# A change to a kernel

A Trainium2 kernel in raw Bass. Each change is traced through the code before it is run; then its result is given, and at the end why.

## The inputs

From the reference program:

~~~python
D_MODEL = 1024
BATCH = 1
SEQ = 512
DEPTH = 1
HEAD_DIM = 128
MIX_WIDTH = D_MODEL
GDN_WIDTH = MIX_WIDTH // 2
RET_WIDTH = MIX_WIDTH - GDN_WIDTH
GDN_HEADS = GDN_WIDTH // HEAD_DIM
RET_HEADS = RET_WIDTH // HEAD_DIM
SHORT_CONV = 4
FFN_CONV = 3
D_FF = ((8 * D_MODEL // 3 + 255) // 256) * 256
CHUNK = 64
RET_ROPE_BASE = 10000.0
EPS = 1e-6
IN_SPLITS = (GDN_WIDTH, GDN_WIDTH, GDN_WIDTH, GDN_WIDTH, GDN_HEADS, GDN_HEADS,
             RET_WIDTH, RET_WIDTH, RET_WIDTH, RET_WIDTH)
IN_COLS = 4 * GDN_WIDTH + 2 * GDN_HEADS + 4 * RET_WIDTH
DEPTH_2 = 2
N_ATTN_HEADS = 8
HEAD_DIM_2 = D_MODEL // 16
ATTN_DIM = N_ATTN_HEADS * HEAD_DIM_2
Q_BLOCK = 128
FORGET_BIAS_MEAN = 3.0
POOL_WINDOWS = (2, 4, 8, 16)
N_POOL_GROUPS = len(POOL_WINDOWS)
POOL_GROUP_DIM = D_MODEL // 8
POOL_DIM = N_POOL_GROUPS * POOL_GROUP_DIM
EVEN_IN_DIM = 3 * ATTN_DIM + N_ATTN_HEADS + POOL_DIM
EVEN_MIX_DIM = ATTN_DIM + POOL_DIM
CONV_DIM = D_MODEL
CONV_WIDTH = 31
D_FF_2 = 2816
def setup_inputs(seed=0):
    out = dict(first_inputs(seed))
    for name, value in second_inputs(seed + 1).items():
        if name != "x":
            out[name + "_2"] = value
    return out
def setup_inputs(seed=0):
    import zlib
    import numpy as np
    out = dict(_drawn_inputs(seed))
    spreads = {}
    factors = {'gdn_norm_w': 5.494,
     'mlp_norm_w': 3.598,
     'even_q_norm_g_2': 5.637,
     'even_k_norm_g_2': 4.501,
     'odd_dw_b_2': 3.266,
     'odd_ln_b_2': 6.625,
     'ffn_conv_b_2': 3.185}
    for name, (base, spread) in spreads.items():
        noise = np.random.default_rng([zlib.crc32(name.encode()), seed]).standard_normal(out[name].shape)
        drawn = base * np.exp(spread * noise) if base else spread * noise
        out[name] = __import__('jax').numpy.asarray(drawn.astype(out[name].dtype))
    for name, factor in factors.items():
        out[name] = (out[name] * factor).astype(out[name].dtype)
    return out
~~~

## The kernel

This version passes the check below. Parts that the changes do not touch are left out, as marked.

~~~python
from collections import namedtuple
from contextlib import ExitStack
import numpy as np
import concourse.bass as bass
from concourse import mybir
F32 = mybir.dt.float32
F32R = mybir.dt.float32r
ALU = mybir.AluOpType
ACT = mybir.ActivationFunctionType
AX = mybir.AxisListType.X
P = 128
S = 512
D = 1024
DK = D // P
TB = S // P
F_FF = 2816
FC = F_FF // P
HEADS = 4
AH, AD = 8, 64
TAPS_GDN, TAPS_FF, TAPS_DW = 4, 3, 31
# ... lines 21 to 36 left out
COLS = dict(attn_norm=DK, mlp_norm=DK, final_norm=DK, even_norm=DK, odd_norm=DK, ffn_norm0=DK, ffn_norm1=DK,
            ln_g=DK, ln_b=DK, dw_b=DK, pool_scale=len(WINDOWS), gdn_norm=1, q_norm=1, k_norm=1,
            a_log=1, ab_bias=1, b_f=1, gdn_conv=12 * TAPS_GDN, mlp_conv=2 * FC * TAPS_FF,
            ffn_conv0=2 * FC * TAPS_FF, ffn_conv1=2 * FC * TAPS_FF, ffn_bias0=2 * FC, ffn_bias1=2 * FC,
            dw=DK * TAPS_DW)
COL_AT, _at = {}, 0
for _n, _w in COLS.items():
    COL_AT[_n] = _at
    _at += _w
NCOLS = _at
DOWN = (("a", 8), ("b", 8), ("c", 6))
def feed_order(f):
    return [(f"{f}_up", i, BLK) for i in range(2 * FC)] + \
           [(f"{f}_down_{n}", m, w * P) for m in range(DK) for n, w in DOWN]
PIECES = [("w_in", i, BLK) for i in range(32)] + \
         [("out_ret", i, S) for i in range(DK)] + \
         [("out_gdn", i, S) for i in range(DK)] + feed_order("ff_a") + \
         [("even_in", i, BLK) for i in range(16)] + [("out_pool", i, S) for i in range(DK)] + \
         [("out_att", i, S) for i in range(DK)] + feed_order("ff_b") + \
         [("pw1", i, BLK) for i in range(2 * DK)] + [("pw2", i, BLK) for i in range(DK)] + feed_order("ff_c")
EVEN_BLOCKS = (("k", 0), ("q", 0), ("u", 0), ("k", 1), ("q", 1), ("u", 1), ("u", 2), ("k", 2), ("q", 2), ("u", 3), ("k", 3), ("q", 3))
FILL = EVEN_BLOCKS[3:] + (("out", 0), ("out", 1), ("out", 2), None, ("out", 3), ("out", 4), ("out", 5), ("out", 6), ("out", 7))
SLOTTED = len(FILL)
HALVED = FILL.index(None)
STEPS = HEADS * TB
NORMED = {1: 2, 2: 3, 5: 4, 6: 5, 8: 6, 9: 7}
FORGOTTEN = {0: 2, 3: 3, 5: 4, 7: 5, 10: 6, 11: 7}
LATE = {2: 0, 4: 1, 6: 2, 8: 3}
POOLS = {0: 0, 3: 1, 5: 2, 7: 3}
NPIECES = len(PIECES)
PIECE_AT = {(_n, _i): _at for _at, (_n, _i, _w) in enumerate(PIECES)}
NORMS = ("attn_norm", "mlp_norm", "even_norm", "ffn_norm0", "odd_norm", "ffn_norm1")
class Counts:
    def __init__(self):
        self.made, self.met, self.newest = {}, {}, None
    def give(self, sem):
        self.made[sem] = self.made.get(sem, 0) + 1
        self.newest = sem
        return sem
    def own(self, sem):
        return self.made[sem]
    def latest(self):
        return self.newest, self.made[self.newest]
    def due(self, sem, k=1):
        self.met[sem] = self.met.get(sem, 0) + k
        return self.met[sem]
def names(**members):
    return namedtuple("Names", members)(**members)
def packs(ch):
    return WHOLE if ch == DK - 1 else PACKED
GROUPS = 32 + 2 * DK + (2 * FC + DK) + 16 + 2 * DK + (2 * FC + DK) + 3 * DK + (2 * FC + DK)
CONV_AT = GROUPS - (2 * FC + DK) - 3 * DK
ROOT_COUNT = {0: 1, 1: 2, 3: 5, 4: 6, 5: 7}
SMALL = 2 * P
COMMON = 3 * DK * S + RAWS * BLK + 2 * RING * BLK + NCOLS + SMALL + 4 * S + DK + TB + 1
ARENA = 212800 // 4 - COMMON - 24
SEMS = """cols_ready cols_rest consts_ready mix_ready mask_ready decay_ready even_ready out_stored
 hi_ready lo_ready block_done evac eps_ready vec_step act_step
 nh_ready sq_ready nl_ready acc_done stat_done root_done root_stored rcol_ready wfe_ready
 sqb_ready accb_done second_sum
 tap_done conv_done silu_done glu_done ah_ready al_ready
# ... lines 98 to 104 stand in the diff
 f_for_act f_logged f_rows att_squared att_summed att_logged att_root att_scaled
 mixed_ready pooled pool_hi pool_low forget_ready scores_done scored powers weights_ready turned turned_ready
 att_done att_hi att_low
 sigmoid_done first_tap taps_done taps_used pivot_done pivot_ready
 u_chunks u_square u_squared ln_sums ln_done delta_ready variance rstd_ready ln_scaled ln_silu ln_hi ln_low""".split()
def allocate(nc, ctx):
    def sb(name, shape, dt=F32):
        return ctx.enter_context(nc.sbuf_tensor(name, shape, dt))
    consts = sb("consts", [P, SMALL])
    return names(
        res=sb("res", [P, DK, S]), nh=sb("nh", [P, DK, S], F32R), nl=sb("nl", [P, DK, S], F32R),
        raw=sb("raw", [P, RAWS, BLK]), wh=sb("wh", [P, RING, BLK], F32R), wl=sb("wl", [P, RING, BLK], F32R),
        cols=sb("cols", [P, NCOLS]), consts=consts, ones=consts[:, 0:P], ident=consts[:, P:2 * P],
        acc=sb("acc", [P, S]), r=sb("r", [P, S]), sq=sb("sq", [P, 2, S]), wfe=sb("wfe", [P, DK]), rcol=sb("rcol", [P, TB]),
        eps=sb("eps", [P, 1]),
        bank=[ctx.enter_context(nc.psum_tensor(f"bank{i}", [P, S], F32)) for i in range(8)],
        raw_ready=[ctx.enter_context(nc.semaphore(f"raw_ready{i}")) for i in range(RAWS)],
        packed=[ctx.enter_context(nc.semaphore(f"packed{i}")) for i in range(KEPT)],
        shifted=[ctx.enter_context(nc.semaphore(f"shifted{i}")) for i in range(KEPT)],
        row_ready=[ctx.enter_context(nc.semaphore(f"row_ready{i}")) for i in range(2)],
        x_ready=[ctx.enter_context(nc.semaphore(f"x_ready{i}")) for i in range(DK)],
        **{s: ctx.enter_context(nc.semaphore(s)) for s in SEMS})
def col(c, name, k=0, parts=P):
    at = COL_AT[name] + k
    return c.cols[0:parts, at:at + 1]
def odd_blocks(t, lv):
    return t.rearrange("p (b two w) -> p b two w", two=2, w=1 << lv)[:, :, 1, :]
def heads32(t):
    return t.rearrange("p (h n) -> p h n", n=Q)
def heads_view(t):
    return t.rearrange("p (h n) -> p h n", h=HEADS)
def tap_bank(ch):
    return 4 + ch % 2 if ch < DK - 2 else ch - (DK - 2)
def tensor_program(c, m1, ff, m2, cf, e):
    n = Counts()
    bank = c.bank
    held = {}
    at = dict(piece=0, group=0)
    def mm(out, lhsT, rhs, start, stop):
        return e.matmul(out, lhsT, rhs, start=start, stop=stop, skip_group_check=True)
    def split_product(out, wh, wl, xh, xl, start, stop):
        mm(out, wh, xh, start, False)
        mm(out, wh, xl, False, False)
        return mm(out, wl, xh, False, stop)
    def take(j):
        if j in held:
            e.wait_ge(c.evac, held[j] + 1)
        held[j] = at["group"]
        at["group"] += 1
    def vacate(j):
        if j in held:
            e.wait_ge(c.evac, held[j] + 1)
            del held[j]
    def piece(j, xh, xl, ks, first=True, last=True, ready=None, base=0):
        g = at["piece"]
        at["piece"] += 1
        e.wait_ge(c.lo_ready, g + 1)
        for i, k in enumerate(ks):
            if ready is not None:
                e.wait_ge(ready, base + k + 1)
            done = split_product(bank[j][:, :], c.wh[:, g % RING, i * P:(i + 1) * P], c.wl[:, g % RING, i * P:(i + 1) * P],
                                 xh[:, k, :], xl[:, k, :], first and i == 0, last and i == len(ks) - 1)
# ... lines 167 to 194 left out
    def token_pieces(ready=None, base=0, between=None, fn=None):
        for w in range(RING):
# ... lines 197 to 201 left out
            for t in range(TB):
                if w == 0:
                    take(t)
                for k in (2 * w, 2 * w + 1):
                    ts, ws = slice(t * P, (t + 1) * P), slice((k % 2) * S, (k % 2 + 1) * S)
# ... lines 207 to 215 left out
    def feed_forward(i):
# ... lines 217 to 223 left out
        for m in range(DK):
# ... lines 225 to 227 left out
            for p, (_, w) in enumerate(DOWN):
                piece(j, ff.yh, ff.yl, range(k0, k0 + w), first=p == 0, last=p == len(DOWN) - 1,
# ... lines 230 to 233 left out
        piece(j, yh, yl, range(HEADS), ready=ready, base=base)
# ... lines 235 to 242 left out
            token_sums(0)
        if s == 5:
            e.wait_ge(c.mix_ready, 16 * 2)
            e.wait_ge(c.gate_scaled, 1)
            mm(bank[4][0:64, :], m1.gate_sums, m1.ln, True, True).then_inc(n.give(c.gate_summed), 1)
    token_pieces()
    steps = [(h, j) for h in range(HEADS) for j in range(TB)]
    def ret_scores(s):
        h, j = steps[s]
        if s >= 2:
            e.wait_ge(c.ret_weighed, s - 1)
        mm(bank[2 + s % 2][:, 0:S - j * P], m1.rk[:, h, j * P:(j + 1) * P], m1.rq[:, h, j * P:S],
           True, True).then_inc(n.give(c.ret_scored), 1)
    def ret_output(s):
        h, j = steps[s]
        e.wait_ge(c.ret_weighed, s + 1)
        if j == 0 and h >= 2:
            e.wait_ge(c.ret_copied, h - 1)
        mm(bank[4 + h % 2][:, j * P:S], m1.rv[:, j, h * P:(h + 1) * P], m1.pt[:, s % 3, 0:S - j * P],
           j == 0, j == TB - 1).then_inc(n.give(c.ret_done), 1)
    def head_sum(i):
        e.wait_ge(c.head_squared, i + 1)
        if i >= 6:
            e.wait_ge(c.head_logged, i - 5)
        mm(bank[m1.sum_bank[i % 6]][:, :], c.ones[:, :], m1.hsq[i], True, True).then_inc(n.give(c.head_summed), 1)
    for i in range(12):
        j = i % 2 if i else 6
        take(j)
        piece(j, c.nh, c.nl, range(DK))
        if 1 <= i <= 8:
            ret_output(2 * i - 2)
            ret_output(2 * i - 1)
        if i < 8:
            if i == 0:
                vacate(2)
                vacate(3)
                e.wait_ge(c.rope_done, 2 * HEADS)
            ret_scores(2 * i)
            ret_scores(2 * i + 1)
        if i == 1:
            vacate(6)
            e.wait_ge(c.decay_rows, 1)
            for t in range(TB):
                done = e.transpose(bank[6][:, t * 64:(t + 1) * 64], m1.rows[0:64, t * P:(t + 1) * P], c.ident[0:64, 0:64])
            done.then_inc(n.give(c.gcols_done), 1)
        if i == 9:
            e.wait_ge(c.gcols_ready, 1)
            for q in range(4):
                head_sum(q)
        if i == 10:
            e.wait_ge(c.ret_copied, HEADS)
            for q in range(4, 6):
                head_sum(q)
        if i == 11:
            for q in range(6, 12):
                head_sum(q)
    hs = [slice(h * P, (h + 1) * P) for h in range(HEADS)]
    def four(j, fn):
        for h in range(HEADS):
            done = fn(h, bank[j][:, hs[h]])
        return done
# ... lines 304 to 310 stand in the diff
        piece(i % 2, c.nh, c.nl, range(DK))
        if 1 <= i <= TB:
            t, cs = i - 1, slice((i - 1) * P, i * P)
            if t == 0:
                e.wait_ge(c.head_logged, 12)
                e.wait_ge(c.head_scaled, 12)
            four(chunk_bank(t, 0), lambda h, o: e.transpose(o, m1.gk[:, h, cs], c.ident[:, :])).then_inc(n.give(c.chunk_ready), 1)
            four(chunk_bank(t, 1), lambda h, o: mm(o, m1.gk[:, h, cs], m1.gk[:, h, cs], True, True)).then_inc(n.give(c.chunk_ready), 1)
            four(chunk_bank(t, 2), lambda h, o: mm(o, m1.gk[:, h, cs], m1.gq[:, h, cs], True, True)).then_inc(n.give(c.chunk_ready), 1)
            if t == 0:
                e.wait_ge(c.gdn_silu, 12)
            four(chunk_bank(t, 3), lambda h, o: e.transpose(o, m1.gv[:, h, cs], c.ident[:, :])).then_inc(n.give(c.chunk_ready), 1)
    first = at["piece"]
    parts = iter([(i % 2, first + i - 6, k, DK, c.nh, c.nl) for i in (6, 7) for k in range(DK)] +
                 [(m % 2, first + 2 + m, k, HEADS, m1.yrh, m1.yrl) for m in range(DK) for k in range(HEADS)])
    def weights(count):
        for _ in range(count):
            j, g, k, ks, xh, xl = next(parts)
            if k == 0:
                take(j)
                e.wait_ge(c.lo_ready, g + 1)
                at["piece"] = g + 1
            if g == first + 2:
                e.wait_ge(c.ret_low, k + 1)
            ws = slice(k * P, (k + 1) * P)
            done = split_product(bank[j][:, :], c.wh[:, g % RING, ws], c.wl[:, g % RING, ws], xh[:, k, :], xl[:, k, :],
                                 k == 0, k == ks - 1)
            if k == ks - 1:
                done.then_inc(n.give(c.block_done), 1)
    def blocks_of(pair):
        return [(t, h, b, (t % 2) * HEADS + h) for t in (2 * pair, 2 * pair + 1) for h in range(HEADS) for b in range(NB)]
    def turn(lv, pair):
        e.wait_ge(c.level_done, 2 * (lv - 1) + pair + 1)
        for t, h, b, at8 in blocks_of(pair):
            rows, w = slice(b * Q, (b + 1) * Q), (t * HEADS + h) * Q
            done = mm(bank[2 + pair][rows, at8 * Q // 2:(at8 + 1) * Q // 2], m1.M[rows, t, h * P + b * Q:h * P + (b + 1) * Q],
                      odd_blocks(m1.U3[rows, w:w + Q], lv), True, True)
        done.then_inc(n.give(c.z_done), 1)
    def grow(lv, pair):
        e.wait_ge(c.z_ready, 2 * (lv - 1) + pair + 1)
        e.wait_ge(c.T_ready, 2 * (lv - 1) + pair + 1)
        for t, h, b, at8 in blocks_of(pair):
            rows, w, z = slice(b * Q, (b + 1) * Q), (t * HEADS + h) * Q, (t * HEADS + h) * Q // 2
            done = mm(bank[4 + pair][rows, at8 * Q // 2:(at8 + 1) * Q // 2], m1.T3[rows, w:w + Q],
                      m1.Z3[rows, z:z + Q // 2], True, True)
        done.then_inc(n.give(c.grown), 1)
    all16 = [(t, h, slice((t * HEADS + h) * Q, (t * HEADS + h + 1) * Q)) for t in range(TB) for h in range(HEADS)]
    def turn_pairs():
        e.wait_ge(c.level_done, 2 * LEVELS)
        for t, h, w in all16:
            for b in (0, 2):
                done = mm(bank[6][b * Q:(b + 1) * Q, w], m1.M[(b + 1) * Q:(b + 2) * Q, t, h * P + b * Q:h * P + (b + 1) * Q],
                          m1.U3[(b + 1) * Q:(b + 2) * Q, w], True, True)
        done.then_inc(n.give(c.far_done), 1)
    def grow_pairs():
        e.wait_ge(c.T_ready, 2 * LEVELS)
        e.wait_ge(c.far_z, 2)
        for t, h, w in all16:
            for b in (0, 2):
                rows = slice(b * Q, (b + 1) * Q)
                mm(bank[7][rows, w], m1.T3[rows, w], m1.Z5[rows, w], True, True)
            done = mm(bank[7][Q:2 * Q, w], m1.Z5[0:Q, w], m1.T3[0:Q, w], True, True)
        done.then_inc(n.give(c.far_done), 1)
    def turn_halves():
        e.wait_ge(c.far_taken, 9)
        for t in range(TB):
            for h in range(HEADS):
                at8 = (t % 2) * HEADS + h
                done = mm(bank[2 + t // 2][0:2 * Q, at8 * 2 * Q:(at8 + 1) * 2 * Q], m1.M[2 * Q:P, t, h * P:h * P + 2 * Q],
                          m1.U[2 * Q:P, t, h * P + 2 * Q:(h + 1) * P], True, True)
            if t % 2:
                done.then_inc(n.give(c.far_done), 1)
    def grow_halves():
        e.wait_ge(c.far_z, 4)
        for t in range(TB):
            for h in range(HEADS):
                at8, w = (t % 2) * HEADS + h, slice((t * HEADS + h) * 2 * Q, (t * HEADS + h + 1) * 2 * Q)
# ... lines 388 to 394 stand in the diff
        weights(3)
        grow(lv, 0)
        grow(lv, 1)
        weights(3)
    turn_pairs()
    weights(2)
    grow_pairs()
    weights(2)
    turn_halves()
    weights(1)
    grow_halves()
    weights(2)
    e.wait_ge(c.far_taken, 11)
    for t in range(1, TB):
        four(1 + t, lambda h, o: mm(o, m1.kbg[:, t, hs[h]], m1.U[:, t, hs[h]], True, True)).then_inc(n.give(c.nw_done), 1)
    weights(1)
    def chunk_sum(t):
        e.wait_ge(c.o_squared, t + 1)
        if 1 <= t < TB - 1:
            e.wait_ge(c.o_logged, t)
        mm(bank[6 if t == TB - 1 else 7][:, :], c.ones[:, :], m1.osq[t // (TB - 1)], True, True).then_inc(n.give(c.o_summed), 1)
    e.wait_ge(c.nw_ready, TB - 1)
    for t in range(TB):
        if t > 0:
            e.wait_ge(c.state_ready, t)
        for h in range(HEADS):
            o = bank[2][:, hs[h]]
            done = mm(o, m1.U[:, t, hs[h]], m1.vb[:, t, hs[h]], True, t == 0)
            if t > 0:
                done = mm(o, m1.nw[t][:, hs[h]], m1.state[t % 2][:, hs[h]], False, True)
        done.then_inc(n.give(c.u_done), 1)
        weights(2)
        e.wait_ge(c.u_ready, t + 1)
        if t < TB - 1:
            four(3, lambda h, o: mm(o, m1.kd[:, t, hs[h]], m1.u[:, hs[h]], True, True)).then_inc(n.give(c.ds_done), 1)
        if t >= 2:
            e.wait_ge(c.o_used, t - 1)
        for h in range(HEADS):
            o = bank[4 + t % 2][:, hs[h]]
            if t > 0:
                mm(o, m1.state[t % 2][:, hs[h]], m1.qd[:, h, t * P:(t + 1) * P], True, False)
            done = mm(o, m1.u[:, hs[h]], m1.qk[:, t, hs[h]], t == 0, True)
        done.then_inc(n.give(c.o_done), 1)
        if t >= 1:
            chunk_sum(t - 1)
    chunk_sum(TB - 1)
    weights(2 * HEADS)
    e.wait_ge(c.gdn_low, TB)
    for m in range(DK):
        down_slices(m % 2, m1.ygh, m1.ygl)
    feed_forward(1)
    small = dict(read=None)
    def small_product(lhsT, rhs, done, read, j=7):
        if j == 7:
            e.wait_ge(*small["read"])
            small["read"] = read
        else:
            vacate(j)
        mm(bank[j][:, :], lhsT, rhs, True, True).then_inc(n.give(done), 1)
    def att_sum(i, j=7):
        e.wait_ge(c.att_squared, i + 1)
# ... lines 456 to 626 left out
def scalar_program(c, m1, ff, m2, cf, d, e):
    n = Counts()
    bank = c.bank
    at = dict(feed=0, group=0)
    def act(out, in_, func, sem, **kw):
        return e.activation(out, in_, func, **kw).then_inc(n.give(sem), 1)
# ... lines 633 to 635 left out
    def feed():
# ... lines 637 to 644 left out
        act(c.wh[:, s % RING, 0:w], c.raw[:, s % RAWS, 0:w], ACT.Copy, c.hi_ready)
# ... lines 646 to 648 left out
    def root(i):
        e.wait_ge(c.stat_done, n.due(c.stat_done))
        act(c.r[:, :], bank[7][:, :], ACT.Ln, c.act_step, bias=c.eps[:, 0:1], scale=1.0 / D)
        settle()
        act(c.r[:, :], c.r[:, :], ACT.Exp, c.root_done, scale=-0.5)
    def chunk_split(i, k):
# ... lines 655 to 657 left out
        act(c.nh[:, k, :], c.res[:, k, :], ACT.Copy, c.nh_ready, scale=col(c, name, k) if i != 2 else c.wfe[:, k:k + 1])
# ... lines 659 to 661 left out
        if i == 2:
            if k >= 3:
                e.wait_ge(c.accb_done, k - 2)
            act(ff.accb if k == 0 else ff.sqb[k % 2], c.res[:, k, :], ACT.Square, c.sqb_ready, scale=col(c, "final_norm", k))
# ... lines 666 to 674 left out
    def head_root(src, dst, logged, rooted, count, scale):
        for q in range(count):
            act(dst(q), src(q), ACT.Ln, logged, bias=c.eps[:, 0:1], scale=scale)
        settle()
        for q in range(count):
            act(dst(q), dst(q), ACT.Exp, rooted, scale=-0.5)
    def feed_forward(i, conv, bias):
# ... lines 682 to 684 left out
        for b in range(blocks + 2):
            if b < blocks:
# ... lines 687 to 697 left out
                act(ff.conv[:, b % 4, :], ff.pad[:, b % 3, TAPS_FF - 1:], ACT.Identity if bias else ACT.Copy, c.tap_done,
                    scale=col(c, conv, b * TAPS_FF + TAPS_FF - 1), **kw)
# ... lines 700 to 702 left out
            if b % 2 == 1 and b >= 3:
                f = (b - 3) // 2
                e.wait_ge(c.glu_done, glus + f + 1)
                act(ff.yh[:, f, :], ff.conv[:, (2 * f + 1) % 4, :], ACT.Copy, c.ah_ready)
# ... lines 707 to 713 left out
    for k in range(DK):
# ... lines 715 to 717 left out
        act(c.nh[:, k, :], c.res[:, k, :], ACT.Copy, c.nh_ready, scale=col(c, NORMS[0], k))
# ... lines 719 to 735 left out
    act(m1.ln[0:64, :], m1.az[0:64, :], ACT.Exp, c.act_step, scale=-1.0)
# ... lines 737 to 743 left out
    def square_heads(src, first):
        for q in range(4):
            act(m1.hsq[first + q], src[:, q, :], ACT.Square, c.head_squared)
    def roots_of(first, count, scale):
        e.wait_ge(c.head_summed, first + count)
        head_root(lambda q: bank[m1.sum_bank[(first + q) % 6]][:, :], lambda q: m1.hsq[first + q], c.head_logged, c.head_root,
                  count, scale)
    for i in range(12):
        feed()
        group()
        act(m1.g[i // HEADS][:, i % HEADS, :], m1.pad[:, i % 3, TAPS_GDN - 1:TAPS_GDN - 1 + S], ACT.Copy, c.gdn_tap,
            scale=col(c, "gdn_conv", i * TAPS_GDN + TAPS_GDN - 1))
        if i == 2:
            e.wait_ge(c.gcols_done, 1)
            act(m1.gcols[:, :, :].rearrange("p t r -> p (t r)"), bank[6][:, 0:TB * 64], ACT.Copy, c.gcols_ready)
        if i in (3, 5, 7, 9):
            h = (i - 3) // 2
            e.wait_ge(c.ret_done, TB * h + TB)
            act(m1.oret[:, h, :], bank[4 + h % 2][:, :], ACT.Copy, c.ret_copied)
        if i in (3, 5):
            for h in ((0, 1) if i == 3 else (2, 3)):
                e.wait_ge(c.spread_taken, h + 1)
                act(m1.qd[:, h, :], m1.qd[:, h, :], ACT.Exp, c.spread_used)
        if i in (4, 6):
            first = 0 if i == 4 else 2
            e.wait_ge(c.dec_ready, 2 if i == 4 else HEADS + 1)
            for t in range(TB):
                for h in (first, first + 1):
                    act(m1.M[:, t, h * P:(h + 1) * P], m1.M[:, t, h * P:(h + 1) * P], ACT.Exp, c.act_step, scale=-1.0,
                        bias=m1.gcols[:, t, 32 + h:33 + h])
            pair = m1.qk[:, :, first * P:(first + 2) * P]
            act(pair, pair, ACT.Exp, c.act_step)
        if i == 6:
            act(m1.kds[:, :, :], m1.kds[:, :, :], ACT.Exp, c.act_step)
            act(m1.kbgs[:, :, :], m1.kbgs[:, :, :], ACT.Exp, c.act_step)
            act(m1.beta[:, :, :], m1.gcols[:, :, 32:32 + HEADS], ACT.Exp, c.decayed)
        if i == 8:
            square_heads(m1.gk, 0)
        if i in (4, 6):
            silu(i - 2)
        if 1 <= i <= 9 and i not in (3, 5):
            silu(i - 1)
        if i == 9:
            e.preload_act_table_set(ROOTS)
            e.wait_ge(c.ret_copied, HEADS)
            square_heads(m1.oret, 4)
        if i == 10:
            square_heads(m1.gq, 8)
            roots_of(0, 4, 1.0)
        if i == 11:
            roots_of(4, 2, 1.0 / P)
    roots_of(6, 2, 1.0 / P)
    roots_of(8, 4, 1.0)
    feed()
    for q in (9, 10, 11):
        silu(q)
    def ret_high(i):
        e.wait_ge(c.ret_mix, i + 1)
        act(m1.yrh[:, i, :], c.sq[:, i % 2, :], ACT.Copy, c.ret_hi)
    def gate_silu(i):
        group()
        if i < HEADS:
# ... lines 806 to 817 stand in the diff
    T6 = m1.T6.rearrange("p (a n) -> p a n", n=2 * Q)
    small = m1.U3.rearrange("p (a n) -> p a n", n=Q)
    e.wait_ge(c.cleared, 1 + TB)
    e.wait_ge(c.level_done, 2 * LEVELS)
    for b in (2, 3):
        rows = slice(b * Q, (b + 1) * Q)
        act(U16[rows, :, rows], small[rows], ACT.Copy, c.far_taken)
    feed()
    e.wait_ge(c.far_done, 1)
    rows = slice(2 * Q, 3 * Q)
    act(m1.Z5[rows, :], bank[6][rows, :], ACT.Copy, c.far_z)
    for b in (0, 1):
        rows = slice(b * Q, (b + 1) * Q)
        act(U16[rows, :, rows], small[rows], ACT.Copy, c.far_taken)
    e.wait_ge(c.T_ready, 2 * LEVELS)
    for b in (0, 1):
        rows = slice(b * Q, (b + 1) * Q)
        act(T6[rows, :, rows], m1.T3[rows, :].rearrange("p (a n) -> p a n", n=Q), ACT.Copy, c.far_taken)
    feed()
    e.wait_ge(c.far_done, 2)
    act(U16[0:Q, :, Q:2 * Q], bank[7][0:Q, :].rearrange("p (a n) -> p a n", n=Q), ACT.Copy, c.far_taken, scale=-1.0)
    e.wait_ge(c.far_done, 4)
    act(m1.Z6[:, S:2 * S], bank[3][0:2 * Q, :], ACT.Copy, c.far_z)
    e.preload_act_table_set(ROOTS)
    e.wait_ge(c.far_done, 6)
    act(U16[0:2 * Q, 2 * HEADS:, 2 * Q:P], bank[5][0:2 * Q, :].rearrange("p (a n) -> p a n", n=2 * Q), ACT.Copy, c.far_taken,
        scale=-1.0)
    feed()
    at["group"] += 8
    for t in range(1, TB):
        e.wait_ge(c.nw_done, t)
        act(m1.nw[t], bank[1 + t][:, :], ACT.Copy, c.nw_ready, scale=-1.0)
    def o_square(t):
        e.wait_ge(c.o_done, t + 1)
        act(m1.osq[t // (TB - 1)], bank[4 + t % 2][:, :], ACT.Square, c.o_squared)
    def o_root(t):
        e.wait_ge(c.o_summed, t + 1)
        if 1 <= t < TB - 1:
            e.wait_ge(c.o_used, t)
        ort = m1.ort[t // (TB - 1)]
        act(ort, bank[6 if t == TB - 1 else 7][:, :], ACT.Ln, c.o_logged, bias=c.eps[:, 0:1], scale=1.0 / P)
        settle()
        act(ort, ort, ACT.Exp, c.o_rooted, scale=-0.5)
    def o_high(t):
        e.wait_ge(c.o_mix, t + 1)
        act(m1.ygh[:, :, t * P:(t + 1) * P], heads_view(m1.o[t % 2]), ACT.Copy, c.o_hi)
    for t in range(TB):
        e.wait_ge(c.u_done, t + 1)
        act(m1.u, bank[2][:, :], ACT.Copy, c.u_ready)
        if t in (0, 2):
            feed()
        if t == TB - 1:
            o_square(t)
        if t >= 1:
            o_root(t - 1)
        if t < TB - 1:
            o_square(t)
        if t >= 2:
            o_high(t - 2)
    feed()
    o_root(TB - 1)
# ... lines 879 to 888 left out
    def att_root(i, j=7):
        e.wait_ge(c.att_summed, i + 1)
        act(m2.hsq[i % 2], bank[j][:, :], ACT.Ln, c.att_logged, bias=c.eps[:, 0:1], scale=1.0 / AD)
        settle()
        act(m2.hsq[i % 2], m2.hsq[i % 2], ACT.Exp, c.att_root, scale=-0.5)
    def pool_high(g):
        e.wait_ge(c.pooled, g + 1)
        act(m2.yph[:, g, :], bank[7][:, :], ACT.Copy, c.pool_hi, scale=col(c, "pool_scale", g))
    for w in range(RING):
        feed()
        if w == 1:
            e.wait_ge(c.stat_done, n.due(c.stat_done))
            act(m2.r1, bank[7][:, :], ACT.Ln, c.act_step, bias=c.eps[:, 0:1], scale=1.0 / D)
            settle()
            act(m2.q1, m2.r1, ACT.Exp, c.act_step, scale=-1.0)
            act(m2.r1, m2.r1, ACT.Exp, c.root_done, scale=-0.5)
            e.wait_ge(c.stat_done, n.due(c.stat_done))
            e.wait_ge(c.second_sum, 1)
            act(m2.q1, m2.q1, ACT.Ln, c.act_step, bias=c.eps[:, 0:1], scale=1.0 / D)
            settle()
            act(m2.q1, m2.q1, ACT.Exp, c.root_done, scale=-0.5)
    e.wait_ge(c.f_for_act, 1)
    act(m2.ln[0:AH, :], m2.az[0:AH, :], ACT.Exp, c.act_step, scale=-1.0)
# ... lines 912 to 922 left out
    def softmax(s):
        w = (s % TB + 1) * P
        for q in range(2):
            e.wait_ge(c.scored, 2 * s + q + 1)
            act(m2.p[s % 2][q][:, 0:w], m2.s[q][:, 0:w], ACT.Exp, c.powers, scale=-1.0, bias=m2.nmax[:, q:q + 1],
                accum_out=m2.sum[:, q:q + 1])
    def turn(s):
        w = (s % TB + 1) * P
        for q in range(2):
            e.wait_ge(c.turned, 2 * s + q + 1)
            act(m2.pt[s % 2][q][:, 0:w], bank[4 + q][:, 0:w], ACT.Copy, c.turned_ready)
    def pair_high(p):
        e.wait_ge(c.att_done, TB * (p + 1))
        act(m2.yah[:, p, :], bank[6][:, :], ACT.Copy, c.att_hi)
# ... lines 937 to 962 left out
    for ch in range(DK):
# ... lines 964 to 973 left out
        if ch < DK - 1:
            act(cf.y[:, ch % KEPT, :], cf.pad[:, q, TAPS_DW - 1:TAPS_DW - 1 + S], ACT.Identity, c.first_tap,
                scale=col(c, "dw", ch * TAPS_DW + TAPS_DW - 1), bias=col(c, "dw_b", ch))
        else:
            settle()
            act(cf.y[:, ch % KEPT, :], cf.pivot, ACT.Identity, c.first_tap, scale=-1.0, bias=col(c, "dw_b", ch))
        if ch == LAG + 1:
            e.wait_ge(c.pivot_done, 1)
            act(cf.pivot, bank[6][:, :], ACT.Copy, c.pivot_ready, scale=1.0 / P)
# ... lines 983 to 991 left out
    act(cf.mr, bank[6][:, :], ACT.Square, c.delta_ready, scale=1.0 / D)
    act(cf.delta, bank[6][:, :], ACT.Copy, c.delta_ready, scale=1.0 / D)
    e.wait_ge(c.variance, 1)
    act(cf.rstd, cf.rstd, ACT.Ln, c.act_step, bias=c.eps[:, 0:1])
    settle()
    act(cf.rstd, cf.rstd, ACT.Exp, c.rstd_ready, scale=-0.5)
    e.preload_act_table(ACT.Silu)
    for k in range(DK):
        e.wait_ge(c.ln_scaled, k + 1)
        act(cf.t[k % 3], cf.t[k % 3], ACT.Silu, c.ln_silu, bias=col(c, "ln_b", k), scale=col(c, "ln_g", k))
        settle()
        act(cf.yh[:, k, :], cf.t[k % 3], ACT.Copy, c.ln_hi)
# ... lines 1004 to 1012 left out
def vector_program(c, m1, ff, m2, cf, e):
    n = Counts()
    bank = c.bank
    at = dict(feed=0, piece=0)
    def tt(out, a, b, op, sem):
        return e.tensor_tensor(out, a, b, op).then_inc(n.give(sem), 1)
# ... lines 1019 to 1024 left out
    def clear(t, sem=None, value=0.0):
        e.memset(t, value).then_inc(n.give(sem or c.vec_step), 1)
# ... lines 1027 to 1059 left out
    def feed_forward(i, conv, last=False):
# ... lines 1061 to 1065 left out
        for b in range(blocks + 2):
# ... lines 1067 to 1075 left out
            if 1 <= b <= blocks:
# ... lines 1077 to 1079 left out
                stt(y, x[:, 1:1 + S], col(c, conv, p * TAPS_FF + 1), y, ALU.mult, ALU.add, c.vec_step)
# ... lines 1081 to 1094 left out
        for m in range(DK):
# ... lines 1096 to 1100 left out
            if not last:
# ... lines 1102 to 1121 left out
    def rope(s):
# ... lines 1123 to 1125 left out
        e.stream_shuffle(m1.ropes[2 + s % 2], x, [i ^ 1 for i in range(32)]).then_inc(n.give(c.vec_step), 1)
        tt(m1.ropes[s % 2], x, m1.cos, ALU.mult, c.vec_step)
        settle()
        tt(m1.ropes[2 + s % 2], m1.ropes[2 + s % 2], m1.sin, ALU.mult, c.vec_step)
# ... lines 1130 to 1147 left out
    ts(z, bank[4][0:64, :], col(c, "ab_bias", parts=64), ALU.add, c.vec_step)
    settle()
    ts(az, z, -1.0, ALU.mult, c.vec_step)
# ... lines 1151 to 1173 left out
    def convolve(i):
        x, y = m1.pad[:, i % 3, :], m1.g[i // HEADS][:, i % HEADS, :]
        e.wait_ge(c.gdn_tap, i + 1)
        for tap in (2, 1, 0):
            stt(y, x[:, tap:tap + S], col(c, "gdn_conv", i * TAPS_GDN + tap), y, ALU.mult, ALU.add,
                c.gdn_conv if tap == 0 else c.vec_step)
# ... lines 1180 to 1183 left out
    def decay_of(h):
        src = m1.qd[:, h, :].rearrange("p (t s) -> p t s", s=P)
        gc = m1.gcols[:, :, h:h + 1]
        tt(m1.d, src, gc.to_broadcast([P, TB, P]), ALU.subtract, c.vec_step)
        tt(m1.kds[:, :, h:h + 1], src[:, :, P - 1:P], gc, ALU.subtract, c.spread_taken)
        settle()
        tt(chunk_of_heads(m1.M, h), m1.d, m1.above.unsqueeze(1).to_broadcast([P, TB, P]), ALU.max, c.vec_step)
        tt(chunk_of_heads(m1.qk, h), m1.d, m1.below.unsqueeze(1).to_broadcast([P, TB, P]), ALU.min, c.dec_ready)
    def head_scale(i):
        e.wait_ge(c.head_root, i + 1)
        x = (m1.gk, m1.oret, m1.gq)[i // 4][:, i % 4, :]
        if i // 4 == 2:
            stt(x, x, float(P) ** -0.5, m1.hsq[i], ALU.mult, ALU.mult, c.head_scaled)
        else:
            tt(x, x, m1.hsq[i], ALU.mult, c.head_scaled)
    for i in range(12):
        arrive()
        if i >= 3:
            e.wait_ge(c.gdn_conv, i - 2)
        scaled(m1.pad[:, i % 3, TAPS_GDN - 1:TAPS_GDN - 1 + S], i % 2 if i else 6)
        feed()
        if i == 0:
            e.wait_ge(c.gates_logged, 1)
            e.wait_ge(c.ea_ready, 1)
            a, b = slice(0, HEADS), slice(32, 32 + HEADS)
            ts(m1.az[a, :], m1.z[a, :], 0.0, ALU.max, c.vec_step)
            ts(m1.az[b, :], m1.z[b, :], 0.0, ALU.min, c.vec_step)
            settle()
            tt(m1.az[a, :], m1.az[a, :], m1.ln[a, :], ALU.add, c.vec_step)
            tt(m1.rows[b, :], m1.az[b, :], m1.ln[b, :], ALU.subtract, c.vec_step)
            settle()
            ts(m1.az[a, :], m1.az[a, :], m1.ea[a, :], ALU.mult, c.vec_step, -1.0, ALU.mult)
            settle()
            for t in range(TB):
                cs = slice(t * P, (t + 1) * P)
                e.tensor_tensor_scan(m1.rows[a, cs], c.ones[a, :], m1.az[a, cs], 0.0, ALU.mult, ALU.add).then_inc(
                    n.give(c.decay_rows if t == TB - 1 else c.vec_step), 1)
            e.wait_ge(c.decay_ready, 16)
        if i < 8:
            ret_weigh(2 * i)
            ret_weigh(2 * i + 1)
        if i in (3, 5):
            e.wait_ge(c.gcols_ready, 1)
            if i == 3:
                e.wait_ge(c.mask_ready, 16)
                e.wait_ge(c.spread_ready, 16 * HEADS)
                decay_of(0)
                settle()
                decay_of(1)
            else:
                decay_of(2)
                settle()
                decay_of(3)
                tt(m1.kbgs[:, :, :], m1.gcols[:, :, 0:HEADS], m1.gcols[:, :, 32:32 + HEADS], ALU.add, c.dec_ready)
        if i == 7:
            e.wait_ge(c.decayed, 1)
            ts(m1.cd[:, :, :], m1.qd[:, :, :].rearrange("p h (t s) -> p t h s", s=P)[:, :, :, P - 1], 1.0, ALU.mult, c.vec_step)
        if i >= 1:
            convolve(i - 1)
        if i == 11:
            for q in range(4):
                head_scale(q)
    convolve(11)
    def over_tokens(t):
        return t.unsqueeze(2).to_broadcast([P, HEADS, P])
    def chunk(t):
        def src(g):
# ... lines 1251 to 1261 stand in the diff
    def gate_block(i):
        arrive()
        if i < HEADS:
            scaled(c.sq[:, i % 2, :], i % 2)
        else:
            scaled(m1.gg[:, i - HEADS, :], i % 2)
    def columns(pair, w):
        return slice(pair * 2 * HEADS * w, (pair + 1) * 2 * HEADS * w)
    def flip(pair):
        settle()
        e.transpose(m1.T3[:, columns(pair, Q)], m1.U3[:, columns(pair, Q)]).then_inc(n.give(c.T_ready), 1)
    def first_level(pair):
        settle()
        for t in (2 * pair, 2 * pair + 1):
            for b in range(NB):
                rows = slice(b * Q, (b + 1) * Q)
                e.transpose(heads32(m1.T3[:, t * P:(t + 1) * P])[rows],
                            heads_view(m1.M[:, t, :])[rows, :, b * Q:(b + 1) * Q]).then_inc(n.give(c.vec_step), 1)
        settle()
        turned = m1.T3[:, columns(pair, Q)].rearrange("p (a b two) -> p a b two", b=Q // 2, two=2)[:, :, :, 1]
        z = m1.Z3[:, columns(pair, Q // 2)].rearrange("p (a w) -> p a w", w=Q // 2)
        tt(z, turned, m1.levels[:, 0:Q // 2].unsqueeze(1).to_broadcast([P, 2 * HEADS, Q // 2]), ALU.mult, c.vec_step)
        settle()
        u = odd_blocks(m1.U3[:, columns(pair, Q)], 0)
        tt(u, u, m1.Z3[:, columns(pair, Q // 2)].rearrange("p (b w) -> p b w", w=1), ALU.subtract, c.level_done)
        flip(pair)
    for i in range(TB + 1):
        if i in (2, 3):
            ret_low(i - 2)
            settle()
        gate_block(i)
        if i == 0:
            for q in range(4, 12):
                head_scale(q)
            settle()
        feed()
        if i:
            e.wait_ge(c.gate_silued, i)
            if i == 1:
                e.wait_ge(c.head_scaled, 12)
            tt(c.sq[:, (i - 1) % 2, :], c.sq[:, (i - 1) % 2, :], m1.oret[:, i - 1, :], ALU.mult, c.ret_mix)
            chunk(i - 1)
        if i in (2, 4):
            if i == 2:
                e.wait_ge(c.mask_ready, 16 * 3)
            first_level(i // 2 - 1)
    ret_low(2)
    def mask_turned(lv, pair):
        e.wait_ge(c.z_done, 2 * (lv - 1) + pair + 1)
        w = Q // 2
        tt(m1.Z3[:, columns(pair, w)].rearrange("p (a w) -> p a w", w=w),
           bank[2 + pair][:, 0:2 * HEADS * w].rearrange("p (a w) -> p a w", w=w),
           m1.levels[:, lv * w:(lv + 1) * w].unsqueeze(1).to_broadcast([P, 2 * HEADS, w]), ALU.mult, c.z_ready)
    def take_grown(lv, pair):
        e.wait_ge(c.grown, 2 * (lv - 1) + pair + 1)
        z = bank[4 + pair][:, 0:HEADS * Q]
        u = odd_blocks(m1.U3[:, columns(pair, Q)], lv)
        tt(u, u, z.rearrange("p (b w) -> p b w", w=1 << lv), ALU.subtract, c.level_done)
    U16 = m1.U.rearrange("p t (h n) -> p (t h) n", n=P)
    T6 = m1.T6.rearrange("p (a n) -> p a n", n=2 * Q)
# ... lines 1322 to 1325 left out
    for lv in range(LEVELS):
        if lv == 0:
            gate_block(TB + 1)
            clear(m1.T6, c.cleared)
            ret_low(3)
        else:
# ... lines 1332 to 1339 left out
            tt(m1.qd[:, lv - 1, :], m1.qd[:, lv - 1, :], m1.gq[:, lv - 1, :], ALU.mult, c.vec_step)
# ... lines 1341 to 1348 left out
    rows = slice(2 * Q, 3 * Q)
    ts(U16[rows, :, 3 * Q:P], bank[7][rows, :].rearrange("p (a n) -> p a n", n=Q), -1.0, ALU.mult, c.far_taken)
    rows = slice(Q, 2 * Q)
# ... lines 1352 to 1358 left out
    def o_mix(t):
# ... lines 1360 to 1364 left out
        tt(heads_view(m1.o[t % 2]), heads_view(m1.o[t % 2]), m1.gg[:, :, t * P:(t + 1) * P], ALU.mult, c.o_mix)
    def o_low(t):
        e.wait_ge(c.o_hi, t + 1)
        cs = slice(t * P, (t + 1) * P)
        tt(m1.ygl[:, :, cs], heads_view(m1.o[t % 2]), m1.ygh[:, :, cs].bitcast(F32), ALU.subtract, c.gdn_low)
    for t in range(TB):
        if t > 0 and t < TB - 1:
            e.wait_ge(c.o_done, t)
            tt(heads_view(m1.state[(t + 1) % 2]), heads_view(m1.state[t % 2]), over_tokens(m1.cd[:, t, :]), ALU.mult, c.vec_step)
# ... lines 1374 to 1383 left out
        if t >= 1:
            if t == 1:
                e.wait_ge(c.gate_silued, 2 * HEADS)
# ... lines 1387 to 1408 left out
    def rest(chunks):
        for k in chunks:
            stt(c.res[:, k, :], c.res[:, k, :], col(c, "final_norm", k), m2.r1, ALU.mult, ALU.mult, c.vec_step)
# ... lines 1412 to 1415 left out
    def forget(h):
        e.wait_ge(c.row_ready[h // 2 % 2], 32 * (h // 4 + 1))
        tt(heads_view(m2.ndiag[:, h % 4, :]), heads_view(m2.nrow[:, h % 4, :]),
           m2.causal.unsqueeze(1).to_broadcast([P, TB, P]), ALU.add, c.forget_ready)
    def pool(g):
        x, width, window = m2.pool[:, g % 2, :], 1, WINDOWS[g]
        while width < window:
            y = m2.win[:, 0 if width in (1, 4) else 1, :]
            settle()
            tt(y[:, 2 * width - 1:], x[:, 2 * width - 1:], x[:, width - 1:16 + S - width], ALU.add, c.vec_step)
# ... lines 1426 to 1430 left out
        stt(m2.mixed, x[:, 16:], 1.0 / window, u, ALU.mult, ALU.subtract, c.vec_step)
        settle()
        tt(m2.mixed[:, 0:16], x[:, 16:32], m2.count[:, g * 16:(g + 1) * 16], ALU.mult, c.vec_step)
# ... lines 1434 to 1464 left out
    ts(m2.qs[:, :], col(c, "q_norm"), float(AD) ** -0.5, ALU.mult, c.vec_step)
    clear(m2.unit[0:AH, :], value=1.0)
    e.wait_ge(c.gate_summed, 2)
    ts(z, bank[4][0:AH, :], col(c, "b_f", parts=AH), ALU.add, c.vec_step)
    settle()
    ts(az, z, -1.0, ALU.mult, c.vec_step)
# ... lines 1471 to 1473 left out
    ts(z, z, 0.0, ALU.min, c.vec_step)
    settle()
    tt(z, ln, z, ALU.subtract, c.vec_step)
# ... lines 1477 to 1491 left out
    def softmax(s):
        p, t = s // TB, s % TB
        lo, hi = t * P, (t + 1) * P
        for q in range(2):
# ... lines 1496 to 1499 left out
            src, out, nmax, part = bank[2 + q], m2.s[q], m2.nmax[:, q:q + 1], m2.part[:, q:q + 1]
            if t:
                settle()
                lowest(out[:, 0:lo], src[:, 0:lo], m2.nrow[:, h % 4, 0:lo], -NEG, part, c.vec_step)
                settle()
            lowest(out[:, lo:hi], src[:, lo:hi], m2.ndiag[:, h % 4, lo:hi], part if t else -NEG, nmax, c.scored)
    def normed(s):
        w = (s % TB + 1) * P
        for q in range(2):
            e.wait_ge(c.powers, 2 * s + q + 1)
            e.reciprocal(m2.rsum[:, q:q + 1], m2.sum[:, q:q + 1]).then_inc(n.give(c.vec_step), 1)
# ... lines 1511 to 1548 left out
    def last_taps(ch):
        x, y = cf.pad[:, ch % 2, :], cf.y[:, ch % KEPT, :]
        e.wait_ge(c.first_tap, ch + 1)
        for tap in range(TAPS_DW - 2, 4 * PACKED - 1, -1):
            if tap < TAPS_DW - 2:
                settle()
            stt(y, x[:, tap:tap + S], col(c, "dw", ch * TAPS_DW + tap), y, ALU.mult, ALU.add, c.vec_step)
    def finish(ch):
# ... lines 1557 to 1559 left out
        elif ch >= 2:
            settle()
            tt(y, y, cf.pivot, ALU.subtract, c.vec_step)
# ... lines 1563 to 1579 left out
        if ch == 1:
            tt(cf.sum1, cf.u[:, 0, :], cf.u[:, 1, :], ALU.add, c.vec_step)
        else:
            tt(cf.sum1, cf.sum1, cf.u[:, ch, :], ALU.add, c.vec_step if ch < DK - 2 else c.ln_sums)
# ... lines 1584 to 1587 left out
    for ch in range(DK):
# ... lines 1589 to 1595 left out
        tt(cf.gate[:, q, :], cf.gate[:, q, :], c.r[:, :], ALU.mult, c.vec_step)
# ... lines 1597 to 1617 left out
    def centre(k):
        tt(cf.u[:, k, :], cf.u[:, k, :], cf.delta, ALU.subtract, c.vec_step)
# ... lines 1620 to 1641 left out
    feed_forward(5, "ffn_conv1", last=True)
    assert at["piece"] == NPIECES
def sync_program(c, m1, m2, cf, d, out, e):
    n = Counts()
    def load(to, src, sem):
        e.dma_start(to, src).then_inc(sem, 16)
# ... lines 1648 to 1738 left out
def build(nc, d, out):
    with ExitStack() as ctx:
# ... lines 1741 to 1756 left out
        for name, shape in dict(gcols=(TB, 64), kds=(TB, HEADS), kbgs=(TB, HEADS), beta=(TB, HEADS), cd=(TB, HEADS)).items():
# ... lines 1758 to 1762 left out
        m1 = names(
# ... lines 1764 to 1773 left out
            oret=slots(A, 0, 4), kbg=slots(A, 4, 4), kd=slots(A, 8, 4), vb=slots(A, 12, 4), gg=slots(A, 0, 4),
# ... lines 1775 to 1778 left out
            **arena(ctx, "ret_low", 18 * S, yrl=([P, HEADS, S], F32R)), **arena(ctx, "ret_high", 35 * S, yrh=([P, HEADS, S], F32R)),
# ... lines 1780 to 1935 left out
~~~

## The check

Each version is built for the chip and then run in the instruction-level simulator with its race detector on. The run must end, and the outputs must be finite and agree with the reference within bounds. A version can fail by a data race, a semaphore race, a deadlock, NaN or inf, wrong values, a read of memory that it has not written, or a refusal by the build. The simulator fills memory that was never written with NaN and refuses most reads of bytes that still belong to an earlier tile.

## Change 1, to the kernel above

~~~diff
--- before.py
+++ after.py
@@ -98,7 +98,7 @@
  gate_loaded gate_weights gate_parts gate_scaled gate_summed ea_ready gates_for_act gates_logged rope_done
  ret_scored ret_weighed ret_done ret_copied decay_rows gcols_done gcols_ready rows_stored spread_ready spread_taken spread_used dec_ready decayed
  gdn_tap gdn_conv gdn_silu head_squared head_summed head_logged head_root head_scaled
- chunk_ready chunk_used gate_silued ret_mix ret_hi ret_low
+ chunk_ready chunk_used chunk_scaled gate_silued ret_mix ret_hi ret_low
  z_done z_ready grown level_done T_ready cleared far_done far_z far_taken
  nw_done nw_ready u_done u_ready ds_done state_ready
  o_done o_squared o_summed o_logged o_rooted o_used o_mix o_hi gdn_low
@@ -304,7 +304,11 @@
     def chunk_bank(t, g):
         i = 4 * t + g
         if i >= 6:
-            e.wait_ge(c.chunk_used, i - 5)
+            t0, g0 = divmod(i - 6, 4)
+            if g0 < 3:
+                e.wait_ge(c.chunk_used, 3 * t0 + g0 + 1)
+            if g0 in (0, 3):
+                e.wait_ge(c.chunk_scaled, 2 * t0 + (2 if g0 else 1))
         return 2 + i % 6
     for i in range(6):
         take(i % 2)
@@ -388,7 +392,8 @@
                 done = mm(bank[4 + t // 2][0:2 * Q, at8 * 2 * Q:(at8 + 1) * 2 * Q], m1.T6[:, w], m1.Z6[:, w], True, True)
             if t % 2:
                 done.then_inc(n.give(c.far_done), 1)
-    e.wait_ge(c.chunk_used, 4 * TB)
+    e.wait_ge(c.chunk_used, 3 * TB)
+    e.wait_ge(c.chunk_scaled, 2 * TB)
     for lv in range(1, LEVELS):
         turn(lv, 0)
         turn(lv, 1)
@@ -806,12 +811,21 @@
             act(c.sq[:, i % 2, :], c.sq[:, i % 2, :], ACT.Silu, c.gate_silued)
         else:
             act(m1.gg[:, i - HEADS, :], m1.gg[:, i - HEADS, :], ACT.Silu, c.gate_silued)
+    def chunk_scale(t):
+        for g, dst, factors in ((0, m1.kd, m1.kds), (3, m1.vb, m1.beta)):
+            e.wait_ge(c.chunk_ready, 4 * t + g + 1)
+            for h in range(HEADS):
+                hs = slice(h * P, (h + 1) * P)
+                act(dst[:, t, hs], bank[2 + (4 * t + g) % 6][:, hs], ACT.Copy, c.chunk_scaled if h == HEADS - 1 else c.act_step,
+                    scale=factors[:, t, h:h + 1])
+    e.wait_ge(c.decayed, 1)
     for i in range(TB + 3):
         if i:
             feed()
         gate_silu(i)
         if 1 <= i <= HEADS:
             ret_high(i - 1)
+            chunk_scale(i - 1)
     feed()
     gate_silu(TB + 3)
     U16 = m1.U.rearrange("p t (h n) -> p (t h) n", n=P)
@@ -1251,11 +1265,9 @@
             e.wait_ge(c.chunk_ready, 4 * t + g + 1)
             return bank[2 + (4 * t + g) % 6]
         b = heads_view(src(0)[:, :])
-        tt(heads_view(m1.kbg[:, t, :]), b, over_tokens(m1.kbgs[:, t, :]), ALU.mult, c.vec_step)
-        tt(heads_view(m1.kd[:, t, :]), b, over_tokens(m1.kds[:, t, :]), ALU.mult, c.chunk_used)
+        tt(heads_view(m1.kbg[:, t, :]), b, over_tokens(m1.kbgs[:, t, :]), ALU.mult, c.chunk_used)
         tt(m1.M[:, t, :], src(1)[:, :], m1.M[:, t, :], ALU.mult, c.chunk_used)
         tt(m1.qk[:, t, :], src(2)[:, :], m1.qk[:, t, :], ALU.mult, c.chunk_used)
-        tt(heads_view(m1.vb[:, t, :]), heads_view(src(3)[:, :]), over_tokens(m1.beta[:, t, :]), ALU.mult, c.chunk_used)
     def ret_low(h):
         e.wait_ge(c.ret_hi, h + 1)
         tt(m1.yrl[:, h, :], c.sq[:, h % 2, :], m1.yrh[:, h, :].bitcast(F32), ALU.subtract, c.ret_low)
~~~

### Trace

1. The diff, hunk by hunk.
   - `SEMS`: one new name, `chunk_scaled`.
   - `chunk_bank`: the single wait on `chunk_used` becomes waits on `chunk_used` and/or `chunk_scaled`, chosen by the bank's previous holder. Banks 2 to 7.
   - Tensor program before the level loop: `4 * TB` on `chunk_used` becomes `3 * TB`, plus `2 * TB` on `chunk_scaled`.
   - Scalar program: new `chunk_scale(t)` writes `m1.kd` and `m1.vb` from banks `2 + (4 * t + g) % 6`, g = 0 and 3, with scales `m1.kds`, `m1.beta`; a new wait on `decayed`; a call in trips 1 to 4.
   - Vector program `chunk(t)`: the `kd` and `vb` products go; `kbg` now increments `chunk_used`.

2. Does the semaphore arithmetic hold? Vector gives `chunk_used` for kbg, M, qk: 3t+1, 3t+2, 3t+3. Scalar gives `chunk_scaled` on the last head of kd and of vb: 2t+1, 2t+2.
   - i = 6 (t=1, g=2, bank 2): i-6 = 0, t0=0, g0=0; waits are used >= 1 and scaled >= 1. Both readers of bank 2 are covered.
   - i = 9 (bank 5): t0=0, g0=3; scaled >= 2, the vb read.
   - i = 11 (bank 7): 5, t0=1, g0=1; used >= 5, M of chunk 1.
   - i = 15 (bank 5): 9, t0=2, g0=1; used >= 8.
   - The end waits are 12 and 8, equal to the totals. Each semaphore has one incrementing engine. The refill of every bank is ordered.

3. Can the new waits deadlock? Scalar trip 1 runs `gate_silu(1)`, `ret_high(0)`, then `chunk_scale(0)`, which needs `chunk_ready` 1 and 4. PE issues these after its piece 1, having waited on `head_logged` 12, `head_scaled` 12 and `gdn_silu` 12. The silus precede the scalar loop; the head scales sit in vector trip 0. Chunk 0 uses banks 2 to 5, with no bank wait.
   Trip 2: PE reaches i = 6 and needs scaled 1 from scalar trip 1 and used 1 from vector trip 1, whose `ret_mix` needs only `gate_silued` 1.
   Trip 4: i = 13 needs scaled 4, from trip 2; i = 14 needs used 7 and scaled 5, from trip 3. Scalar trip 3 needs `chunk_ready` 12, whose i = 11 needs used 5 from vector trip 2. Every wait points to an earlier trip. No cycle shows in the printed lines; the bodies of `feed` and `group` are left out.

4. Are the new operands legal and written? ScalarE may read PSUM, and a scale held as a `[P, 1]` pointer is already used with `ACT.Copy`. `factors[:, t, h:h + 1]` comes from (TB, HEADS) tensors, so it is `[128, 1]`; source and destination are 128 wide. `kds` is exponentiated and `beta` written on ScalarE at i == 6, the last giving `decayed`; `e.wait_ge(c.decayed, 1)` waits for completion of that last one on a strict FIFO queue. Initialised reads.

5. Do the new writes of `kd` (slots 8 to 11 of A) and `vb` (12 to 15) trample older data? What those slots held before lies in left-out lines. The new writer still follows `chunk_ready`, which comes after PE's waits for `head_scaled` 12 and `head_logged` 12, and after PE's earlier retention matmuls. That is the same gate the old vector writes had. For readers, PE's `m1.kd` and `m1.vb` matmuls follow scaled >= 8. No ordering gap is visible.

6. Is the moved `kbg` increment sound? It replaces a `vec_step` increment on the same instruction. PE reads `kbg` after used >= 12. Closed by that wait. Nothing removed from `chunk(t)` took the wait for g = 0 away, since `src(0)` remains; the wait for g = 3 now stands in `chunk_scale`.

7. Who touches each PSUM bank while it is filled? Chunk t, g = 0 has two readers on different engines: vector, `tt(heads_view(m1.kbg[:, t, :]), b, ...)`, and scalar, `act(dst[:, t, hs], bank[2 + (4 * t + g) % 6][:, hs], ...)` for `kd`. Both cover all 128 partitions.
   For t = 0 it is bank 2. Vector waits for `chunk_ready` >= 1 and reads; scalar waits for `chunk_ready` >= 1 and reads. Does anything order the two? Scalar's preceding `ret_high(0)` waits for `ret_mix` 1, and vector issues `ret_mix` 1 just before `chunk(0)`. So scalar's kd read is after `ret_mix`, not after kbg. Vector does not wait for `chunk_scaled`, and scalar does not wait for `chunk_used`. Vector's wait for `gate_silued` 1 also lies before both.
   Once `ret_mix` 1 is done and PE sends `chunk_ready` 1, vector's kbg and scalar's kd can start together; scalar's only extra work is a 512-element copy to `yrh`. If PE's transposes come later than that copy, both start on the same increment.

8. Does the same hold for the other chunks? t = 1: 4, bank 6. t = 2: 8, bank 2 + 8 % 6 = 4. t = 3: 12, bank 2. Each time the pair has only `ret_mix` t+1 and `chunk_ready` 4t+1 in common. For g = 3 (banks 5, 3, 7, 5) scalar is the only reader, and g = 1, 2 have vector only, so the conflict is confined to g = 0.

9. Are two reads harmless? As plain data they would be: neither alters the bank. But the Trainium skill's PSUM page states that any two of the three engines on one bank and 32-partition quadrant at once raise a collision, ScalarE-read with VectorE-read included, and that colliding readers mostly get wrong data. All four quadrants coincide here. The printed old code keeps such sharers apart: scalar reads `bank[6][rows, :]` on rows 2Q to 3Q alone, and takes `bank[3]` and `bank[5]` whole; for bank 7 scalar takes rows 0 to Q and the printed vector line rows 2Q to 3Q. Before the change, kbg and kd were two vector instructions on one queue, so no second engine was there.

10. Weighing. Counts, refill waits, progress, operands and consumers all close. What stays open is the unordered pair of bank reads by ScalarE and VectorE in each chunk, first at bank 2 for t = 0. No semaphore separates them on any schedule, so a detector working from ordering should flag it at once. The remaining doubt is whether the check counts read against read. The forecast is a PSUM bank conflict, ahead of any value error.

Verdict before the run: it fails with a data race (chance of passing: 30 in 100).

### Result

The version failed with a data race.

~~~text
PsumBankConflict: PSUM bank conflict (core 0): Activation READ(bank2) and the earlier DVE READ(bank2) both use PSUM bank 2, partitions 0-31, and nothing orders them: the earlier instruction is DVE instruction #204 and engine Activation is only synchronized with DVE instructions through #203.
Prior Instruction I-11949 : DVE TensorTensor wait:S[chunk_ready]>=1 out=[dt.float32@mixer1_arena_set+2048:[[26437, 128], [1, 512]]] in=[dt.float32@bank2_set:[[512, 128], [1, 512]], dt.float32@mixer1_arena_set+26384:[[26437, 128], [1, 4], [0, 128]]] op=AluOpType.mult  update:S[chunk_used]++1
Current Instruction I-9399 : ACT Activation wait:S[chunk_ready]>=1 out=[dt.float32@mixer1_arena_set+4096:[[26437, 128], [1, 128]]] in=[dt.float32@bank2_set:[[512, 128], [1, 128]], 0, dt.float32@mixer1_arena_set+26368:[[26437, 128], [1, 1]], 0] func=ActivationFunctionType.Copy  update:S[act_step]++1
~~~

## Trying a fix

Steps 7 and 8 found this fault. DVE TensorTensor I-11949, giving `chunk_used`, is the kbg product; ACT I-9399, giving `act_step`, is a kd copy. Both wait only for `chunk_ready` 1 on bank 2. Scalar needs chunk t's kbg count, 3t+1, before its kd reads.

~~~diff
--- before.py
+++ after.py
@@ -813,4 +813,5 @@
             act(m1.gg[:, i - HEADS, :], m1.gg[:, i - HEADS, :], ACT.Silu, c.gate_silued)
     def chunk_scale(t):
+        e.wait_ge(c.chunk_used, 3 * t + 1)
         for g, dst, factors in ((0, m1.kd, m1.kds), (3, m1.vb, m1.beta)):
             e.wait_ge(c.chunk_ready, 4 * t + g + 1)
~~~

Scalar starts kd only after kbg of the same chunk has finished, for counts 1, 4, 7 and 10; the tensor engine still refills the bank after both readers. The kbg product follows `ret_mix` t+1, already awaited by scalar, and `chunk_ready` 4t+1, so no cycle appears. Later increments of `chunk_used` follow the counted one on one queue. The main risk is a second fault in left-out arena lines or feeds. Chance of passing: 88 in 100.

The patched version passed the check.

The run confirms that the printed program passes with kbg finished before kd in each chunk; the patched version was not run on a chip. The patch cures the fault and keeps kd and vb on ScalarE. The kd copies now wait for kbg of the same chunk, and vb comes behind kd in the scalar queue. The one line serves all four chunks, and the printed code shows no other place to mend.

## Why change 1 failed

The deciding rule is the one on the Trainium skill's PSUM page: two engines on one bank and quadrant must be ordered, reads against reads included. In the passing kernel kbg and kd were two vector instructions, so no second engine read that bank beside Vector. The page measures error 1004 and mostly wrong data when a ScalarE read and a VectorE read overlap; that overlap was not run on a chip here.

The trace in hindsight. The forecast was right, and by the real cause. Step 7 decided it, and step 8 carried it to every g = 0 chunk.

Step 3 is false where it says vector's `ret_mix` "needs only `gate_silued` 1": at i == 1 the code also has `e.wait_ge(c.head_scaled, 12)`. It is also false in "the head scales sit in vector trip 0": heads 4 to 11 do, while heads 0 to 3 come at i == 11 of the earlier loop. Its "Every wait points to an earlier trip" is false too: scalar trip 1 waits for `chunk_ready` 1 and 4 from PE's trip 1 and for `ret_mix` 1 from vector trip 1. PE's wait for `gdn_silu` 12 comes only before g = 3, so it precedes `chunk_ready` 4 but not `chunk_ready` 1.

Step 9 is false in "takes `bank[3]` and `bank[5]` whole": both lines read `[0:2 * Q, :]`.

The result settles the doubt about read against read: the checker counts it. Steps 3 and 5 rested partly on left-out lines; the patched version passed, so neither hid a fault that the check finds.

To carry over. When part of a PSUM bank's evacuation moves to another engine, check every remaining access by another engine to the same 32-partition quadrants of that bank, reads included: a shared wait on the producer does not order two readers on ScalarE and VectorE.
